# A change to a kernel

A Trainium2 kernel in Tile. Each change is traced through the code before it is run; then its result is given, and at the end why.

## The inputs

From the reference program:

~~~python
D_MODEL = 1024
BATCH = 1
SEQ = 1024
DEPTH = 2
DEC_BATCH = 8
DEC_SEQ = 16
PAST_LEN = 256
CHUNK = 64
HEAD_DIM = 64
N_HEADS_A = 8
BAND_CHUNKS = 8
BAND_PAST = BAND_CHUNKS * CHUNK
MAX_REL = 128
N_HEADS_B = 4
WIDTH_A = N_HEADS_A * HEAD_DIM
WIDTH_B = N_HEADS_B * 2 * HEAD_DIM
ATTN_IN = 3 * WIDTH_A + 3 * WIDTH_B
ATTN_OUT = WIDTH_A + WIDTH_B
CONV_WIDTH = 3
D_FF = -(-8 * D_MODEL // (3 * 256)) * 256
ROPE_THETA = 10000.0
EPS = 1e-6
Q_BLOCK = 128
NEG = -1e30
N_ATTN_LAYERS = (DEPTH + 1) // 2
N_CONV_LAYERS = DEPTH // 2
kernel_name = "chunk_stream_hybrid_band_diff_conv"
_drawn_inputs = setup_inputs
def setup_inputs(seed: int = 0) -> dict:
    key = jax.random.key(seed)
    ks = jax.random.split(key, 32)
    f = jnp.float32
    a_past = min(BAND_PAST, PAST_LEN)
    nrm = lambda k, shape, scale: jax.random.normal(k, shape, f) * scale
    return {
        'x_prompt': nrm(ks[0], (BATCH, SEQ, D_MODEL), 1.0),
        'x_sample': nrm(ks[1], (DEC_BATCH, DEC_SEQ, D_MODEL), 1.0),
        'cache_a_k': nrm(ks[2], (N_ATTN_LAYERS, DEC_BATCH, a_past, N_HEADS_A, HEAD_DIM), 1.0),
        'cache_a_v': nrm(ks[3], (N_ATTN_LAYERS, DEC_BATCH, a_past, N_HEADS_A, HEAD_DIM), 1.0),
        'cache_b_k': nrm(ks[4], (N_ATTN_LAYERS, DEC_BATCH, PAST_LEN, N_HEADS_B, 2, HEAD_DIM), 1.0),
        'cache_b_v': nrm(ks[5], (N_ATTN_LAYERS, DEC_BATCH, PAST_LEN, N_HEADS_B, 2 * HEAD_DIM), 1.0),
        'state_conv': nrm(ks[6], (N_CONV_LAYERS, DEC_BATCH, CONV_WIDTH - 1, D_MODEL), 1.0),
        'norm_mix': 1.0 + nrm(ks[7], (DEPTH, D_MODEL), 0.02),
        'norm_ffn': 1.0 + nrm(ks[8], (DEPTH, D_MODEL), 0.02),
        'norm_final': 1.0 + nrm(ks[9], (D_MODEL,), 0.02),
        'w_attn_in': nrm(ks[10], (N_ATTN_LAYERS, D_MODEL, ATTN_IN), D_MODEL ** -0.5),
        'w_attn_out': nrm(ks[11], (N_ATTN_LAYERS, ATTN_OUT, D_MODEL), ATTN_OUT ** -0.5),
        'rel_bias': nrm(ks[12], (N_ATTN_LAYERS, N_HEADS_A, 2 * MAX_REL + 1), 0.1),
        'lambda_q1': nrm(ks[13], (N_ATTN_LAYERS, HEAD_DIM), 0.1),
        'lambda_k1': nrm(ks[14], (N_ATTN_LAYERS, HEAD_DIM), 0.1),
        'lambda_q2': nrm(ks[15], (N_ATTN_LAYERS, HEAD_DIM), 0.1),
        'lambda_k2': nrm(ks[16], (N_ATTN_LAYERS, HEAD_DIM), 0.1),
        'subln_g': 1.0 + nrm(ks[17], (N_ATTN_LAYERS, 2 * HEAD_DIM), 0.02),
        'w_conv_in': nrm(ks[18], (N_CONV_LAYERS, D_MODEL, 3 * D_MODEL), D_MODEL ** -0.5),
        'conv_w': nrm(ks[19], (N_CONV_LAYERS, CONV_WIDTH, D_MODEL), CONV_WIDTH ** -0.5),
        'w_conv_out': nrm(ks[20], (N_CONV_LAYERS, D_MODEL, D_MODEL), D_MODEL ** -0.5),
        'w_ffn_gate': nrm(ks[21], (DEPTH, D_MODEL, D_FF), D_MODEL ** -0.5),
        'w_ffn_up': nrm(ks[22], (DEPTH, D_MODEL, D_FF), D_MODEL ** -0.5),
        'w_ffn_down': nrm(ks[23], (DEPTH, D_FF, D_MODEL), D_FF ** -0.5),
    }
def setup_inputs(seed=0):
    import zlib
    import numpy as np
    out = dict(_drawn_inputs(seed))
    spreads = {}
    factors = {'norm_ffn': 2.728, 'norm_final': 2.846, 'rel_bias': 7.019, 'subln_g': 3.652}
    for name, (base, spread) in spreads.items():
        noise = np.random.default_rng([zlib.crc32(name.encode()), seed]).standard_normal(out[name].shape)
        drawn = base * np.exp(spread * noise) if base else spread * noise
        out[name] = __import__('jax').numpy.asarray(drawn.astype(out[name].dtype))
    for name, factor in factors.items():
        out[name] = (out[name] * factor).astype(out[name].dtype)
    return out
~~~

## The kernel

This version passes the check below. Parts that the changes do not touch are left out, as marked.

~~~python
import heapq
import math
from contextlib import ExitStack
import numpy as np
import concourse.bass as bass
import concourse.tile as tile
from concourse import mybir
from concourse.masks import make_identity
F32 = mybir.dt.float32
F32R = mybir.dt.float32r
I32 = mybir.dt.int32
AF = mybir.ActivationFunctionType
ALU = mybir.AluOpType
DRAM = bass.MemoryType.DRAM
PSUM = bass.MemoryType.PSUM
P = 128
D = 1024
SEQ = 1024
DB, DS = 8, 16
NS = DB * DS
T = SEQ + NS
NB = 3
BLK = T // NB
KT = D // P
FF = 2816
FT = FF // P
PAST = 256
HD = 64
NHA, NHB = 8, 4
EPS = 1e-6
NEG = -1e30
LAM_INIT = 0.8 - 0.6 * math.exp(-0.0)
NA = 25
CHUNK = 4
PACE = 4.25
LAG = 8
TURN = 6
RBUFS = {"st": 6, "k": 2, "q": 2, "v": 4, "pT": 2, "ot": 2, "kc": 1, "vc": 1, "se": 3, "os": 2, "ks": 1, "qbd": 2, "vn": 1,
         "smask": 1, "bmask": 1, "rb": 3}
GBUFS = ({"bias": 2, "sb": 1, "e": 9}, {"tab": 2, "e": 5})
class Loom:
    def __init__(self):
        self.now, self.n, self.heap = 0, 0, []
    def spawn(self, gen, wait=0):
        self.n += 1
        heapq.heappush(self.heap, (self.now + wait, self.n, gen))
    def step(self):
        self.now += 1
        while self.heap and self.heap[0][0] <= self.now:
            at, n, gen = heapq.heappop(self.heap)
            wait = next(gen, None)
            if wait is not None:
                heapq.heappush(self.heap, (at + wait, n, gen))
    def drain(self):
        while self.heap:
            self.step()
class Banks:
    def __init__(self, tc, name, bufs):
        self.tc, self.name, self.bufs = tc, name, bufs
    def __enter__(self):
        self.stack = ExitStack().__enter__()
        self.pools = {t: self.stack.enter_context(self.tc.tile_pool(name=f"{self.name}{t}", bufs=n, space=PSUM, reuse_waits="tile")) for t, n in self.bufs.items()}
        return self
    def __exit__(self, *a):
        return self.stack.__exit__(*a)
    def tile(self, shape, dt, tag, name):
        return self.pools[tag].tile(shape, dt, tag=tag, name=name)
class K:
    def __init__(self, ctx, tc, i, o):
        self.tc, self.nc, self.i, self.o = tc, tc.nc, i, o
        self.ctx = ctx
        pool = lambda name, bufs, **kw: ctx.enter_context(tc.tile_pool(name=name, bufs=bufs, **kw))
        self.cp = pool("const", 1)
        self.tp = pool("tmp", 2)
        self.dp = pool("scratch", 1, space=DRAM)
        self.n = 0
    def slot(self, name, shape=(P, T), dt=F32):
        self.n += 1
        return self.ap_.tile(list(shape), dt, tag="A", name=f"{name}_{self.n}")
    def tmp(self, name, shape, dt=F32, bufs=2):
        self.n += 1
        return self.tp.tile(list(shape), dt, tag=name, name=f"{name}_{self.n}", bufs=bufs)
    def get(self, tag, name, shape, dt=F32):
        self.n += 1
        pool, bufs = (self.rp, RBUFS[tag]) if tag in RBUFS else (self.gp, self.gbufs[tag])
        return pool.tile(list(shape), dt, tag=tag, name=f"{name}_{self.n}", bufs=bufs)
    def stage(self, name, dt=F32):
        return self.get("rb" if name == "rb" else "st", name, (P, BLK), dt)
    def early(self, name, dt=F32):
        return self.get({"sq": "ot", "ssq": "se", "diag": "pT", "rb": "rb"}[name], name, (P, BLK), dt)
    def small(self, name, dt=F32):
        self.n += 1
        return self.bp.tile([P, BLK], dt, tag=name, name=f"{name}_{self.n}", bufs=4 if name == "rb" else 2)
    def psum(self, pp, tag, shape=(P, BLK)):
        self.n += 1
        return pp.tile(list(shape), F32, tag=tag, name=f"ps_{tag}_{self.n}")
    def consts(self):
        nc, i, cp = self.nc, self.i, self.cp
        self.ident = cp.tile([P, P], F32, name="ident")
        make_identity(nc, self.ident)
        self.ones = cp.tile([P, P], F32, name="ones")
        nc.vector.memset(self.ones, 1.0)
        self.onesr = cp.tile([P, P], F32R, name="onesr")
        nc.vector.tensor_copy(self.onesr, self.ones)
        self.g = cp.tile([P, 5, KT], F32, name="gains")
        nc.sync.dma_start(self.g, i["gains"])
    def weights(self, src):
        nc = self.nc
        self.n += 1
        n = self.n
        raw = self.wp.tile([P, 8, P], F32, tag="wr", name=f"wr_{n}", bufs=2)
        nc.sync.dma_start(raw, src)
        hi = self.wp.tile([P, 8, P], F32R, tag="wh", name=f"wh_{n}", bufs=self.wbufs)
        lo = self.wp.tile([P, 8, P], F32R, tag="wl", name=f"wl_{n}", bufs=self.wbufs)
        nc.scalar.copy(hi, raw)
        nc.vector.tensor_tensor(lo, raw, hi.bitcast(F32), ALU.subtract)
        return hi, lo
    def mm3(self, ps, pairs, step=None):
        nc = self.nc
        n = len(pairs)
        for j, (wh, wl, xh, xl) in enumerate(pairs):
            nc.tensor.matmul(ps, wh, xh, start=(j == 0), stop=False)
            nc.tensor.matmul(ps, wh, xl, start=False, stop=False)
            nc.tensor.matmul(ps, wl, xh, start=False, stop=(j == n - 1))
            if step is not None:
                step()
    def product(self, ps, w, h, c, step=None):
        self.mm3(ps, [(w[0][:, k, :], w[1][:, k, :], h[k][0][:, c], h[k][1][:, c]) for k in range(KT)], step)
    def begin_norm(self, gi, htile, pp, tag, tmp=None, early=False):
        return {"gi": gi, "h": [None] * KT, "rb": [None] * NB, "acc": [None] * NB, "new": htile, "pp": pp, "tag": tag, "tmp": tmp or self.small, "early": early}
    def norm_tile(self, st, m, b, xb):
        nc = self.nc
        c = slice(b * BLK, (b + 1) * BLK)
        if st["new"] is not None:
            if st["h"][m] is None:
                st["h"][m] = (st["new"]("hh"), st["new"]("hl"))
            hi, lo = st["h"][m]
            gs = self.g[:, st["gi"], m:m + 1]
            if st["early"] and m % 2:
                nc.gpsimd.tensor_scalar(hi[:, c], xb, gs, 1.0, ALU.mult, ALU.mult)
            else:
                nc.scalar.activation(hi[:, c], xb, AF.Copy, scale=gs)
            nc.vector.scalar_tensor_tensor(lo[:, c], xb, gs, hi[:, c].bitcast(F32), ALU.mult, ALU.subtract)
        if not st["early"]:
            self.norm_sum(st, m, b, xb)
    def norm_sum(self, st, m, b, xb):
        nc = self.nc
        tp = st["tmp"]
        sq = tp("sq")
        nc.scalar.activation(sq, xb, AF.Square)
        if st["acc"][b] is None:
            st["acc"][b] = sq
        else:
            acc = tp("ssq")
            eng = nc.vector if st["early"] and m % 3 else nc.gpsimd
            eng.tensor_tensor(acc, st["acc"][b], sq, ALU.add)
            st["acc"][b] = acc
        if m == KT - 1:
            ps = self.sums(st["pp"], st["tag"], st["acc"][b])
            r = self.rstd(ps[:, :3], 3, D)
            q = self.spread(st["pp"], st["tag"], r, tp)
            rb = tp("rb")
            nc.scalar.copy(rb, q)
            st["rb"][b] = rb
    def sums(self, pp, tag, sq):
        ps = self.psum(pp, tag)
        for j in range(3):
            self.nc.tensor.matmul(ps[:, j:j + 1], sq[:, j * P:(j + 1) * P], self.ones[:, 0:1], start=True, stop=True)
        return ps
    def rstd(self, sums, n, width):
        nc = self.nc
        ve = nc.vector
        v = self.tmp("rv", (P, n))
        ve.tensor_scalar(v, sums, 1.0 / width, EPS, ALU.mult, ALU.add)
        w = self.tmp("rw", (P, n))
        ve.tensor_scalar(w.bitcast(I32), v.bitcast(I32), 1, None, ALU.logical_shift_right)
        y = self.tmp("ry", (P, n))
        ve.tensor_scalar(y.bitcast(I32), w.bitcast(I32), -1.0, float(0x5F3759DF), ALU.mult, ALU.add)
        t = self.tmp("rt", (P, n))
        for _ in range(3):
            ve.scalar_tensor_tensor(t, y, -0.5, y, ALU.mult, ALU.mult)
            ve.tensor_tensor(t, t, v, ALU.mult)
            ve.scalar_tensor_tensor(y, t, 1.5, y, ALU.add, ALU.mult)
        return y
    def spread(self, pp, tag, r, tp):
        nc = self.nc
        parts = self.tmp("rp", (P, 2, 3), F32R)
        nc.vector.tensor_copy(parts[:, 0], r)
        nc.vector.tensor_tensor(parts[:, 1], r, parts[:, 0].bitcast(F32), ALU.subtract)
        ps = self.psum(pp, tag)
        for p in range(2):
            dg = tp("diag", F32R)
            for j in range(3):
                nc.vector.tensor_scalar(dg[:, j * P:(j + 1) * P], self.ident, parts[:, p, j:j + 1].bitcast(F32), None, ALU.mult)
            nc.tensor.matmul(ps, self.onesr, dg, start=(p == 0), stop=(p == 1))
        return ps
    def accumulate(self, pp, x, y, wsrc, last=None, step=None):
        nc = self.nc
        nk = len(y)
        per = 8 // nk
        cut = [slice(b * BLK, (b + 1) * BLK) for b in range(NB)]
        def one(w, m, b):
            mm = m % per
            ps = self.psum(pp, "g")
            self.mm3(ps, [(w[0][:, mm * nk + k, :], w[1][:, mm * nk + k, :], y[k][0][:, cut[b]], y[k][1][:, cut[b]]) for k in range(nk)], step)
            nc.vector.tensor_tensor(x[m][:, cut[b]], ps, x[m][:, cut[b]], ALU.add)
        if last is None:
            for mg in range(KT // per):
                w = self.weights(wsrc[mg])
                for m in range(mg * per, (mg + 1) * per):
                    for b in range(NB):
                        one(w, m, b)
        else:
            w = [self.weights(wsrc[mg]) for mg in range(KT // per)]
            for b in range(NB):
                for m in range(KT):
                    one(w[m // per], m, b)
                    last(m, b)
    def split(self, src):
        nc = self.nc
        hi = self.slot("sh", dt=F32R)
        lo = self.slot("sl", dt=F32R)
        nc.scalar.copy(hi, src)
        nc.vector.tensor_tensor(lo, src, hi.bitcast(F32), ALU.subtract)
        return hi, lo
    def lam(self):
        nc, i, cp = self.nc, self.i, self.cp
        lt = self.get("st", "lamin", (P, 4, HD))
        src = i["lam"]
        nc.sync.dma_start(lt, bass.AP(src.tensor, src.offset, [[0, P], [HD, 4], [1, HD]]))
        sm = cp.tile([P, 2], F32, name="lamsm")
# ... lines 232 to 235 left out
        lam = cp.tile([P, 1], F32, name="lam")
# ... lines 237 to 239 left out
        pm = cp.tile([P, 2], F32, name="pm")
        nc.sync.dma_start(pm, i["parity"])
        lc = cp.tile([P, 1], F32, name="lamc")
        nc.vector.tensor_scalar(lc, pm[:, 1:2], lam, pm[:, 0:1], ALU.mult, ALU.add)
        self.lamc = lc
        sg = cp.tile([P, 1], F32, name="sublg")
        nc.sync.dma_start(sg, i["subln"])
        gs = cp.tile([P, 1], F32, name="subls")
        nc.vector.tensor_scalar(gs, sg, 1.0 - LAM_INIT, None, ALU.mult)
        self.gsub = gs
    def tables(self, rb):
        nc, i = self.nc, self.i
        t = [self.get("tab", nm, (P, T)) for nm in ("cos", "sin")]
        self.rot = []
        for b in range(NB):
            c = slice(b * BLK, (b + 1) * BLK)
            for z, nm in zip(t, ("cos", "sin")):
                nc.sync.dma_start(z[:, c], i[nm][:, c])
            nc.vector.tensor_tensor(t[0][:, c], t[0][:, c], rb[b], ALU.mult)
            nc.gpsimd.tensor_tensor(t[1][:, c], t[1][:, c], rb[b], ALU.mult)
            self.rot.append((t[0][:, c], t[1][:, c]))
    def project(self, pp, st, g, ft, loom, order, w, banks=""):
        nc, i = self.nc, self.i
        h = st["h"]
        u = {}
        for n, (kind, b) in enumerate(order):
            if kind not in w:
                w[kind] = self.weights(i["w_in"][12 * g + 4 * kind + ft])
            c = slice(b * BLK, (b + 1) * BLK)
            ps = self.psum(pp, (banks + "g" * len(order))[n], (P, 512))[:, :BLK]
            self.product(ps, w[kind], h, c, loom.step)
            rb = st["rb"][b]
            z = self.get("st", "z", (P, BLK))
            np_ = BLK if b < 2 else SEQ - 2 * BLK
            if kind == 2:
                nc.vector.tensor_tensor(z, ps, rb, ALU.mult)
                self.out_v(g, ft, b, z)
                loom.spawn(self.token_v(pp, g, u, b, z), 5)
                continue
            if g == 0:
                nc.vector.tensor_tensor(z, ps, rb, ALU.mult)
            else:
                if self.rot is None:
                    self.tables(st["rb"])
                sw = self.get("st", "sw", (P, BLK))
                for q in range(4):
                    y = (q ^ 1) * 32
                    nc.scalar.copy(sw[q * 32:(q + 1) * 32, :], ps[y:y + 32, :])
                nc.vector.tensor_tensor(z, ps, self.rot[b][0], ALU.mult)
                nc.gpsimd.tensor_tensor(sw, sw, self.rot[b][1], ALU.mult)
                nc.gpsimd.tensor_tensor(z, z, sw, ALU.add)
            hi = self.get("st", "zh", (P, BLK), F32R)
            lo = self.get("st", "zl", (P, BLK), F32R)
            by = 0.125 if kind == 0 else 1.0
            nc.gpsimd.tensor_scalar(hi, z, by, 1.0, ALU.mult, ALU.mult)
            nc.vector.scalar_tensor_tensor(lo, z, by, hi.bitcast(F32), ALU.mult, ALU.subtract)
            pc = slice(b * BLK, b * BLK + np_)
            nc.sync.dma_start(self.qkd[kind][0][g][ft][:, pc], hi[:, :np_].bitcast(F32))
            nc.sync.dma_start(self.qkd[kind][1][g][ft][:, pc], lo[:, :np_].bitcast(F32))
            if kind == 1:
                self.out_k(g, ft, b, z, np_)
# ... lines 301 to 313 left out
    def token_v(self, pp, g, u, b, z):
        pt = self.psum(pp, "t", (P, 512))
        for j in range(3):
            self.nc.tensor.transpose(pt[:, j * P:(j + 1) * P], z[:, j * P:(j + 1) * P], self.ident)
        self.split_v(g, u, b, pt)
        return
        yield
    def out_k(self, g, ft, b, z, np_):
        nc, o = self.nc, self.o
        first = SEQ - 512 if g == 0 else 0
        dst = o["akp" if g == 0 else "bkp"][ft]
        self.out_cols(dst, z, b, np_, first)
        if b == 2:
            nc.sync.dma_start(o["aks" if g == 0 else "bks"][ft], z[:, np_:])
    def out_v(self, g, ft, b, z):
        nc, o = self.nc, self.o
        first = SEQ - 512 if g == 0 else 0
        np_ = BLK if b < 2 else SEQ - 2 * BLK
        self.out_cols(o["avp" if g == 0 else "bvp"][ft], z, b, np_, first)
        if b == 2:
            nc.sync.dma_start(o["avs" if g == 0 else "bvs"][ft], z[:, np_:])
    def out_cols(self, dst, z, b, np_, first):
        a = max(first, b * BLK)
        e = b * BLK + np_
        if e > a:
            self.nc.sync.dma_start(dst[:, a - first:e - first], z[:, a - b * BLK:np_])
# ... lines 340 to 343 left out
        nt = 3 if b < 2 else 2
        k = slice(3 * b, 3 * b + nt)
        src = pt[:, :nt * P].rearrange("p (k f) -> p k f", f=P)
# ... lines 347 to 359 left out
    def load_k(self, g, h):
        nc = self.nc
        ft, rows = h // 2, slice((h % 2) * HD, (h % 2) * HD + HD)
        ks = self.get("k", "k", (P, SEQ), F32R)
        for p in range(2):
            nc.sync.dma_start(ks[p * HD:(p + 1) * HD, :].bitcast(F32), self.qkd[1][p][g][ft, rows, :])
        return ks
    def load_q(self, q, g, h, c):
        nc = self.nc
        ft, rows = h // 2, slice((h % 2) * HD, (h % 2) * HD + HD)
        for p in range(2):
            for half in range(2):
                nc.sync.dma_start(q[half * HD:(half + 1) * HD, p, :].bitcast(F32), self.qkd[0][p][g][ft, rows, c])
    def scores(self, pp, q, ks, qc, bias, i0, lo_t, W):
# ... lines 374 to 398 left out
        return e, rc, n
    def attend(self, pp, loom, g, ft, u):
        nc, i = self.nc, self.i
        if g == 0:
# ... lines 403 to 421 left out
        else:
            ks = [self.load_k(1, 2 * ft + m) for m in range(2)]
            for p in range(4):
# ... lines 425 to 439 left out
                loom.spawn(self.values_b(pp, loom, u["v"], tiles, ft, p), LAG)
    def split_p(self, pt, parts, zero):
        nc = self.nc
        both = self.get("pT", "pT", (P, 2, 512), F32R)
        if zero is not None:
            nc.gpsimd.memset(both[:, :, zero].bitcast(F32), 0.0)
        for c in parts:
            nc.scalar.copy(both[:, 0, c], pt[:, c])
            nc.vector.tensor_tensor(both[:, 1, c], pt[:, c], both[:, 0, c].bitcast(F32), ALU.subtract)
        return both
    def values_a(self, pp, loom, vs, tiles, ft, hh, gr):
        nc = self.nc
        pv = self.psum(pp, "v", (P, 512))
        first = 4 * gr
        fills = ([0], [1], [2, 3]) if gr == 0 else ([4], [3], [5], [2], [1, 6], [0, 7])
        def out(fill, pos, both, last):
            for kt in fill:
                a, z = pos[kt]
# ... lines 458 to 470 left out
        for x_, fill in enumerate(fills):
# ... lines 472 to 491 left out
            yield 4 * PACE / len(fills)
    def values_b(self, pp, loom, v, tiles, h, p):
        nc = self.nc
        vh, vl = v
# ... lines 496 to 509 left out
        for kp in range(p + 1):
# ... lines 511 to 518 left out
            yield 4 * PACE / (p + 1)
    def sample(self, pp, loom, g, ft, u):
        nc, i = self.nc, self.i
        if g == 0:
# ... lines 523 to 528 left out
        for half in range(2):
# ... lines 530 to 577 left out
            else:
                nc.vector.tensor_copy(os_, po[:, :4 * DS].rearrange("p (b t) -> p b t", t=DS))
            nc.sync.dma_start(self.od[g][ft, :, SEQ + half * 64:SEQ + half * 64 + 64], os_.rearrange("p b t -> p (b t)"))
            yield 8 * PACE - LAG - TURN
    def subln(self, pp, h):
        nc = self.nc
        for b in range(NB):
            c = slice(b * BLK, (b + 1) * BLK)
            o = self.get("st", "ob", (P, BLK))
            nc.sync.dma_start(o, self.od[1][h][:, c])
            sq = self.get("st", "osq", (P, BLK))
            nc.scalar.activation(sq, o, AF.Square)
            yield 11
            ps = self.sums(pp, "t", sq)
            r = self.rstd(ps[:, :3], 3, 2 * HD)
            yield 12
            q = self.spread(pp, "t", r, self.stage)
            nc.vector.scalar_tensor_tensor(o, o, self.gsub, q, ALU.mult, ALU.mult)
            nc.sync.dma_start(self.on[h][:, c], o)
    def attention(self, c):
        nc, i, tc = self.nc, self.i, self.tc
        dp = self.dp
        qk = lambda nm, w: dp.tile([4, P, w], F32, name=nm)
        self.qkd = [[[qk(f"s{kind}{p}{g}", SEQ) for g in range(2)] for p in range(2)] for kind in range(2)]
        self.od = [qk(f"o{g}", T) for g in range(2)]
        self.on = qk("on", T)
        self.rot = None
        loom = Loom()
        right = ExitStack()
        pool = lambda st_, name, **kw: st_.enter_context(tc.tile_pool(name=name, bufs=1, reuse_waits="tile", **kw))
        self.wp = pool(right, "w1", side="right")
        self.wbufs = 2
        self.rp = pool(right, "attn", side="right")
        pp = right.enter_context(Banks(tc, "ps1", {"g": 2, "s": 3, "t": 2, "v": 1}))
        group = ExitStack()
        hst = ExitStack()
        hp = pool(hst, "h1")
        def new(name):
            self.n += 1
            return hp.tile([P, T], F32R, tag="h", name=f"{name}_{self.n}", bufs=2 * KT)
        st = self.begin_norm(0, new, pp, "t", self.early, early=True)
# ... lines 619 to 637 left out
        def switch():
            group.close()
            self.gp, self.gbufs = pool(group, "attn0", side="right"), GBUFS[0]
            return
            yield
        plain = [(kind, b) for kind in (1, 0, 2) for b in range(NB)]
        for g in (1, 0):
            for ft in range(4):
                order = plain
                if g == 1 and ft == 0:
                    order = [(kind, b) for b in range(NB) for kind in (1, 0)] + plain[6:]
                u = self.project(pp, st, g, ft, loom, order, w0, "ggsssv" if w0 else "")
                w0 = {}
                start = 1
                if g == 0:
                    start = (20, 15, 8, 1)[ft]
                    if ft == 0:
                        loom.spawn(switch(), 20)
                loom.spawn(self.attend(pp, loom, g, ft, u), start)
                loom.spawn(self.sample(pp, loom, g, ft, u), start + 3)
                if g == 1:
                    loom.spawn(self.subln(pp, ft), 108)
        hst.close()
        self.xp = pool(c, "x")
        x = []
        for m in range(KT):
            self.n += 1
            x.append(self.xp.tile([P, T], F32, tag=f"x{m}", name=f"x_{self.n}"))
        ys = ExitStack()
        yp = pool(ys, "y1")
        yB = []
        for h in range(4):
            self.n += 1
            hi = yp.tile([P, T], F32R, tag="y", name=f"yh_{self.n}", bufs=8)
            lo = yp.tile([P, T], F32R, tag="y", name=f"yl_{self.n}", bufs=8)
            for b in range(NB):
                cc = slice(b * BLK, (b + 1) * BLK)
                o = self.get("st", "on", (P, BLK))
                nc.sync.dma_start(o, self.on[h][:, cc])
                nc.scalar.copy(hi[:, cc], o)
                nc.vector.tensor_tensor(lo[:, cc], o, hi[:, cc].bitcast(F32), ALU.subtract)
            yB.append((hi, lo))
        for m in range(KT):
            nc.sync.dma_start(x[m], i["xT"][m])
        self.accumulate(pp, x, yB, i["w_aoB"][0], step=loom.step)
        loom.drain()
        ys.close()
        group.close()
        right.close()
        return x
    def mix_out(self, pp, new, x):
        nc, i = self.nc, self.i
        y = []
        for ft in range(4):
            t = self.slot("o")
            nc.sync.dma_start(t, self.od[0][ft])
            y.append(self.split(t))
        self.accumulate(pp, x, y[:2], i["w_aoA"][0])
        st = self.begin_norm(1, new, pp, "n")
        self.accumulate(pp, x, y[2:], i["w_aoA"][1], lambda m, b: self.norm_tile(st, m, b, x[m][:, b * BLK:(b + 1) * BLK]))
        return st
    def ffn(self, pp, li, x, st, last):
        nc, i = self.nc, self.i
        h = st["h"]
        groups = [list(range(a, min(a + CHUNK, FT))) for a in range(0, FT, CHUNK)]
        for c, fts in enumerate(groups):
            ys = []
            for f in fts:
                wg = self.weights(i["w_gu"][li, f, 0])
                wu = self.weights(i["w_gu"][li, f, 1])
                yh = self.slot("yh", dt=F32R)
                yl = self.slot("yl", dt=F32R)
                for b in range(NB):
                    cs = slice(b * BLK, (b + 1) * BLK)
                    pg = self.psum(pp, "g")
                    self.product(pg, wg, h, cs)
                    pu = self.psum(pp, "g")
                    self.product(pu, wu, h, cs)
                    rb = st["rb"][b]
                    tg = self.small("tg")
                    nc.vector.tensor_tensor(tg, pg, rb, ALU.mult)
                    nc.scalar.activation(tg, tg, AF.Silu)
                    tu = self.small("tu")
                    nc.vector.tensor_tensor(tu, pu, rb, ALU.mult)
                    nc.vector.tensor_tensor(tu, tg, tu, ALU.mult)
                    nc.scalar.copy(yh[:, cs], tu)
                    nc.vector.tensor_tensor(yl[:, cs], tu, yh[:, cs].bitcast(F32), ALU.subtract)
                ys.append((yh, yl))
            self.accumulate(pp, x, ys, i["w_down"][li][c], last if c == len(groups) - 1 else None)
    def conv(self, pp, x, st, last):
        nc, i, o = self.nc, self.i, self.o
        W = SEQ + 2
        SW = DS + 2
        h, rb = st["h"], st["rb"]
        tok = lambda z: z.rearrange("p (b t) -> p b t", t=DS)
        cuts = [slice(b * BLK, (b + 1) * BLK) for b in range(NB)]
        fts = 0
        for nk, wsrc in ((4, i["w_cout4"]), (2, i["w_cout2a"]), (2, i["w_cout2b"])):
            ys = []
            for f in range(fts, fts + nk):
                def product(kind, b):
                    ps = self.psum(pp, "g")
                    self.product(ps, w[kind], h, cuts[b])
                    return ps
                cc = self.slot("cc")
                w = {}
                w[1] = self.weights(i["w_cin"][8 + f])
                for b in range(NB):
                    nc.vector.tensor_tensor(cc[:, cuts[b]], product(1, b), rb[b], ALU.mult)
                w[2] = self.weights(i["w_cin"][16 + f])
                xi = self.slot("xi", (P, W + DB * SW))
                xp = xi[:, :W]
                xs = xi[:, W:].rearrange("p (b t) -> p b t", t=SW)
                nc.gpsimd.memset(xp[:, 0:2], 0.0)
                nc.sync.dma_start(xs[:, :, 0:2], i["cstate"][f])
                for b in range(NB):
                    nc.vector.tensor_tensor(cc[:, cuts[b]], product(2, b), cc[:, cuts[b]], ALU.mult)
                    a = b * BLK
                    n = BLK if b < 2 else SEQ - a
                    nc.gpsimd.tensor_tensor(xp[:, 2 + a:2 + a + n], cc[:, a:a + n], rb[b][:, :n], ALU.mult)
                    if b == 2:
                        nc.gpsimd.tensor_tensor(xs[:, :, 2:], tok(cc[:, SEQ:]), tok(rb[b][:, n:]), ALU.mult)
                nc.sync.dma_start(o["cp"][f], xp[:, SEQ:SEQ + 2])
                nc.sync.dma_start(o["cs"][f], xs[:, :, DS:DS + 2])
                cv = cc
                cvs = tok(cv[:, SEQ:])
                tap = [self.cw[:, j, f:f + 1] for j in range(3)]
                nc.gpsimd.tensor_scalar(cv[:, :SEQ], xp[:, 2:], tap[2], 1.0, ALU.mult, ALU.mult)
                nc.gpsimd.tensor_scalar(cvs, xs[:, :, 2:], tap[2], 1.0, ALU.mult, ALU.mult)
                for j in (1, 0):
                    nc.vector.scalar_tensor_tensor(cv[:, :SEQ], xp[:, j:j + SEQ], tap[j], cv[:, :SEQ], ALU.mult, ALU.add)
                    nc.vector.scalar_tensor_tensor(cvs, xs[:, :, j:j + DS], tap[j], cvs, ALU.mult, ALU.add)
                for b in range(NB):
                    nc.gpsimd.tensor_tensor(cv[:, cuts[b]], cv[:, cuts[b]], rb[b], ALU.mult)
                w[0] = self.weights(i["w_cin"][f])
                for b in range(NB):
                    nc.vector.tensor_tensor(cv[:, cuts[b]], product(0, b), cv[:, cuts[b]], ALU.mult)
                ys.append(self.split(cv))
            fts += nk
            self.accumulate(pp, x, ys, wsrc, last if fts == KT else None)
    def run(self):
        nc, i, o, tc = self.nc, self.i, self.o, self.tc
        self.consts()
        c = self.ctx.enter_context(ExitStack())
        x = self.attention(c)
        with ExitStack() as c:
            pool = lambda name, **kw: c.enter_context(tc.tile_pool(name=name, bufs=1, reuse_waits="tile", **kw))
            self.ap_ = c.enter_context(tc.tile_pool(name="acts", bufs=NA, reuse_waits="tile"))
            self.wp = pool("w2", side="right")
            self.bp = pool("blk", side="right")
            self.wbufs = 3
            pp = c.enter_context(Banks(tc, "ps2", {"g": 7, "n": 1}))
            new = lambda name: self.slot(name, dt=F32R)
            col = lambda t, b: t[:, b * BLK:(b + 1) * BLK]
            self.cw = self.tmp("convw", (P, 3, KT), bufs=1)
            nc.sync.dma_start(self.cw, i["convw"])
            st1 = self.mix_out(pp, new, x)
            st2 = self.begin_norm(2, new, pp, "n")
            self.ffn(pp, 0, x, st1, lambda m, b: self.norm_tile(st2, m, b, col(x[m], b)))
            st3 = self.begin_norm(3, new, pp, "n")
            self.conv(pp, x, st2, lambda m, b: self.norm_tile(st3, m, b, col(x[m], b)))
            st4 = self.begin_norm(4, None, pp, "n")
            def final(m, b):
                self.norm_tile(st4, m, b, col(x[m], b))
                if m == KT - 1:
                    for mm in range(KT):
                        xb = col(x[mm], b)
                        nc.vector.scalar_tensor_tensor(xb, xb, self.g[:, 4, mm:mm + 1], st4["rb"][b], ALU.mult, ALU.mult)
                        nc.sync.dma_start(col(o["yT"][mm], b), xb)
            self.ffn(pp, 1, x, st3, final)
def layouts(inp):
    a = {k: np.asarray(v) for k, v in inp.items()}
    c = np.ascontiguousarray
    cat = np.concatenate
    d = {}
    x = cat([a["x_prompt"].reshape(SEQ, D), a["x_sample"].reshape(NS, D)], 0)
    d["xT"] = c(x.T).reshape(KT, P, T)
    col = lambda v: v.reshape(KT, P).T
    d["gains"] = c(np.stack([col(a["norm_mix"][0]), col(a["norm_ffn"][0]), col(a["norm_mix"][1]), col(a["norm_ffn"][1]), col(a["norm_final"])], 1))
    d["convw"] = c(np.stack([col(a["conv_w"][0, j]) for j in range(3)], 1))
    w = a["w_attn_in"][0]
    d["w_in"] = c(w.reshape(KT, P, 24, P).transpose(2, 1, 0, 3))
    def acc(wm, nk):
        k = wm.shape[0] // P
        per = 8 // nk
        z = wm.reshape(k // nk, nk, P, KT // per, per, P)
        return c(z.transpose(0, 3, 2, 4, 1, 5)).reshape(k // nk, KT // per, P, 8, P)
    d["w_aoA"] = acc(a["w_attn_out"][0][:512], 2)
    d["w_aoB"] = acc(a["w_attn_out"][0][512:], 4)
    d["w_cout4"] = acc(a["w_conv_out"][0][:512], 4)[0]
    d["w_cout2a"] = acc(a["w_conv_out"][0][512:768], 2)[0]
    d["w_cout2b"] = acc(a["w_conv_out"][0][768:], 2)[0]
    d["w_cin"] = c(a["w_conv_in"][0].reshape(KT, P, 24, P).transpose(2, 1, 0, 3))
    gu = np.stack([a["w_ffn_gate"], a["w_ffn_up"]], 1)
    d["w_gu"] = c(gu.reshape(2, 2, KT, P, FT, P).transpose(0, 4, 1, 3, 2, 5))
    d["w_down4"] = np.stack([acc(a["w_ffn_down"][l][:2560], 4) for l in range(2)])
    d["w_down2"] = np.stack([acc(a["w_ffn_down"][l][2560:], 2) for l in range(2)])
    tab = a["rel_bias"][0]
    def rel(off, nq, nk):
        return tab[:, np.clip(off + np.arange(nq)[:, None] - np.arange(nk)[None, :], -128, 128) + 128]
    d["bias_p"] = c(rel(512, P, 640))
    old, new = rel(PAST, DS, PAST), rel(0, DS, DS)
    rows = lambda z: z.reshape(4, 1, 2, DS, -1).repeat(4, 1).reshape(4, P, -1)
    old, new = rows(old), rows(np.tile(new, (1, 1, DB)))
    d["bias_s"] = c(cat([new[:, :, :P], old, new[:, :, :P]], 2))
    off = np.where(np.arange(P)[:, None] // 32 == np.arange(P)[None, :] // DS, 0.0, NEG).astype(np.float32)
    m = np.full((P, P), NEG, np.float32)
    sm = [m.copy(), m.copy()]
    sm[0][:, :64] = off[:, :64]
    sm[1][:, 64:] = off[:, :64]
    d["smask"] = c(cat([sm[0], np.zeros((P, PAST), np.float32), sm[1]], 1))
    d["lam"] = c(np.stack([a["lambda_q1"][0], a["lambda_k1"][0], a["lambda_q2"][0], a["lambda_k2"][0]]))
    d["subln"] = c(a["subln_g"][0].reshape(P, 1))
    par = (np.arange(P) // DS) % 2
    d["parity"] = c(np.stack([1 - par, par], 1).astype(np.float32))
    pos = cat([np.arange(SEQ), np.tile(PAST + np.arange(DS), DB)]).astype(np.float32)
    inv = (np.float32(10000.0) ** (-np.arange(32, dtype=np.float32) / np.float32(32))).astype(np.float32)
    ang = (pos[None, :] * inv[:, None]).astype(np.float32)
    d["cos"] = c(np.tile(np.cos(ang), (4, 1)).astype(np.float32))
    s = np.sin(ang).astype(np.float32)
    d["sin"] = c(cat([-s, s, -s, s], 0))
    ck = [a["cache_a_k"][0].reshape(2, 4, PAST, 4, P), a["cache_b_k"][0].reshape(2, 4, PAST, 4, P)]
    d["ck"] = c(np.stack([z.transpose(3, 0, 4, 1, 2) for z in ck]))
    cv = [a["cache_a_v"][0].reshape(2, 4, 2, P, 4, P), a["cache_b_v"][0].reshape(2, 4, 2, P, 4, P)]
    d["cv"] = c(np.stack([z.transpose(4, 0, 3, 1, 2, 5) for z in cv]))
    d["cstate"] = c(a["state_conv"][0].transpose(2, 0, 1).reshape(KT, P, DB, 2))
    return d
OUTS = {
# ... lines 866 to 882 left out
def kernel(**inputs):
# ... lines 884 to 889 left out
    for name, a in d.items():
        arrays[f"in_{name}"] = a
        i[name] = nc.dram_tensor(f"in_{name}", a.shape, mybir.dt.from_np(a.dtype), kind="ExternalInput").ap()
    for name, shape in OUTS.items():
        o[name] = nc.dram_tensor(f"out_{name}", shape, F32, kind="ExternalOutput").ap()
# ... lines 895 to 901 left out
~~~

## The check

Each version is built for the chip and then run in the instruction-level simulator with its race detector on. The run must end, and the outputs must be finite and agree with the reference within bounds. A version can fail by a data race, a semaphore race, a deadlock, NaN or inf, wrong values, a read of memory that it has not written, or a refusal by the build. The simulator fills memory that was never written with NaN and refuses most reads of bytes that still belong to an earlier tile. Tile gives a tile its slot at its first write; tiles of one tag take their slots in the order in which the code first writes them, while other ready work may be reordered; a deadlock over slots is found when the kernel is built.

## Change 1, to the kernel above

~~~diff
--- before.py
+++ after.py
@@ -30,7 +30,7 @@
 EPS = 1e-6
 NEG = -1e30
 LAM_INIT = 0.8 - 0.6 * math.exp(-0.0)
-NA = 25
+NY = 8
 CHUNK = 4
 PACE = 4.25
 LAG = 8
@@ -74,9 +74,10 @@
         self.tp = pool("tmp", 2)
         self.dp = pool("scratch", 1, space=DRAM)
         self.n = 0
+        self.late = []
     def slot(self, name, shape=(P, T), dt=F32):
         self.n += 1
-        return self.ap_.tile(list(shape), dt, tag="A", name=f"{name}_{self.n}")
+        return self.yp.tile(list(shape), dt, tag="y", name=f"{name}_{self.n}", bufs=NY)
     def tmp(self, name, shape, dt=F32, bufs=2):
         self.n += 1
         return self.tp.tile(list(shape), dt, tag=name, name=f"{name}_{self.n}", bufs=bufs)
@@ -90,7 +91,7 @@
         return self.get({"sq": "ot", "ssq": "se", "diag": "pT", "rb": "rb"}[name], name, (P, BLK), dt)
     def small(self, name, dt=F32):
         self.n += 1
-        return self.bp.tile([P, BLK], dt, tag=name, name=f"{name}_{self.n}", bufs=4 if name == "rb" else 2)
+        return self.bp.tile([P, BLK], dt, tag=name, name=f"{name}_{self.n}", bufs={"rb": 4, "nv": 1, "nt": 1}.get(name, 2))
     def psum(self, pp, tag, shape=(P, BLK)):
         self.n += 1
         return pp.tile(list(shape), F32, tag=tag, name=f"ps_{tag}_{self.n}")
@@ -124,6 +125,10 @@
             nc.tensor.matmul(ps, wl, xh, start=False, stop=(j == n - 1))
             if step is not None:
                 step()
+        for late in self.late:
+            late[0] -= 1
+        while self.late and self.late[0][0] <= 0:
+            self.late.pop(0)[1]()
     def product(self, ps, w, h, c, step=None):
         self.mm3(ps, [(w[0][:, k, :], w[1][:, k, :], h[k][0][:, c], h[k][1][:, c]) for k in range(KT)], step)
     def begin_norm(self, gi, htile, pp, tag, tmp=None, early=False):
@@ -152,31 +157,55 @@
             st["acc"][b] = sq
         else:
             acc = tp("ssq")
-            eng = nc.vector if st["early"] and m % 3 else nc.gpsimd
+            eng = nc.vector if (st["early"] and m % 3) or (st["new"] is None and m == KT - 1) else nc.gpsimd
             eng.tensor_tensor(acc, st["acc"][b], sq, ALU.add)
             st["acc"][b] = acc
         if m == KT - 1:
-            ps = self.sums(st["pp"], st["tag"], st["acc"][b])
-            r = self.rstd(ps[:, :3], 3, D)
+            if st["early"]:
+                self.norm_narrow(st, b)()
+            elif st["new"] is not None:
+                self.norm_wide(st, b)
+            elif b < NB - 1:
+                self.late.append([3, lambda: self.late.append([6, self.norm_narrow(st, b)])])
+            else:
+                while self.late:
+                    self.late.pop(0)[1]()
+                self.norm_narrow(st, b)()
+    def norm_narrow(self, st, b):
+        tp = st["tmp"]
+        ps = self.sums(st["pp"], st["tag"], st["acc"][b])
+        r = self.rstd(ps[:, :3], D, *[self.tmp(t, (P, 3)) for t in "vty"])
+        def rest():
             q = self.spread(st["pp"], st["tag"], r, tp)
-            rb = tp("rb")
-            nc.scalar.copy(rb, q)
-            st["rb"][b] = rb
+            rb = st["rb"][b] = tp("rb")
+            self.nc.scalar.copy(rb, q)
+            if "then" in st:
+                st["then"](b, q, rb)
+        return rest
+    def norm_wide(self, st, b):
+        nc = self.nc
+        tp = st["tmp"]
+        acc = st["acc"][b]
+        hi, lo = tp("part", F32R), tp("part", F32R)
+        nc.scalar.copy(hi, acc)
+        nc.vector.tensor_tensor(lo, acc, hi.bitcast(F32), ALU.subtract)
+        st["rb"][b] = tp("rb")
+        def rest():
+            ps = self.psum(st["pp"], st["tag"])
+            nc.tensor.matmul(ps, self.onesr, hi, start=True, stop=False)
+            nc.tensor.matmul(ps, self.onesr, lo, start=False, stop=True)
+            self.rstd(ps, D, tp("nv"), tp("nt"), st["rb"][b])
+        self.late.append([4, rest])
     def sums(self, pp, tag, sq):
         ps = self.psum(pp, tag)
         for j in range(3):
             self.nc.tensor.matmul(ps[:, j:j + 1], sq[:, j * P:(j + 1) * P], self.ones[:, 0:1], start=True, stop=True)
         return ps
-    def rstd(self, sums, n, width):
-        nc = self.nc
-        ve = nc.vector
-        v = self.tmp("rv", (P, n))
+    def rstd(self, sums, width, v, t, y):
+        ve = self.nc.vector
         ve.tensor_scalar(v, sums, 1.0 / width, EPS, ALU.mult, ALU.add)
-        w = self.tmp("rw", (P, n))
-        ve.tensor_scalar(w.bitcast(I32), v.bitcast(I32), 1, None, ALU.logical_shift_right)
-        y = self.tmp("ry", (P, n))
-        ve.tensor_scalar(y.bitcast(I32), w.bitcast(I32), -1.0, float(0x5F3759DF), ALU.mult, ALU.add)
-        t = self.tmp("rt", (P, n))
+        ve.tensor_scalar(t.bitcast(I32), v.bitcast(I32), 1, None, ALU.logical_shift_right)
+        ve.tensor_scalar(y.bitcast(I32), t.bitcast(I32), -1.0, float(0x5F3759DF), ALU.mult, ALU.add)
         for _ in range(3):
             ve.scalar_tensor_tensor(t, y, -0.5, y, ALU.mult, ALU.mult)
             ve.tensor_tensor(t, t, v, ALU.mult)
@@ -194,14 +223,14 @@
                 nc.vector.tensor_scalar(dg[:, j * P:(j + 1) * P], self.ident, parts[:, p, j:j + 1].bitcast(F32), None, ALU.mult)
             nc.tensor.matmul(ps, self.onesr, dg, start=(p == 0), stop=(p == 1))
         return ps
-    def accumulate(self, pp, x, y, wsrc, last=None, step=None):
+    def accumulate(self, pp, x, y, wsrc, last=None, step=None, banks="g"):
         nc = self.nc
         nk = len(y)
         per = 8 // nk
         cut = [slice(b * BLK, (b + 1) * BLK) for b in range(NB)]
         def one(w, m, b):
             mm = m % per
-            ps = self.psum(pp, "g")
+            ps = self.psum(pp, banks[(m * NB + b) % len(banks)], (P, 512))[:, :BLK]
             self.mm3(ps, [(w[0][:, mm * nk + k, :], w[1][:, mm * nk + k, :], y[k][0][:, cut[b]], y[k][1][:, cut[b]]) for k in range(nk)], step)
             nc.vector.tensor_tensor(x[m][:, cut[b]], ps, x[m][:, cut[b]], ALU.add)
         if last is None:
@@ -262,6 +291,7 @@
         nc, i = self.nc, self.i
         h = st["h"]
         u = {}
+        tag = "e" if banks else "st"
         for n, (kind, b) in enumerate(order):
             if kind not in w:
                 w[kind] = self.weights(i["w_in"][12 * g + 4 * kind + ft])
@@ -269,7 +299,7 @@
             ps = self.psum(pp, (banks + "g" * len(order))[n], (P, 512))[:, :BLK]
             self.product(ps, w[kind], h, c, loom.step)
             rb = st["rb"][b]
-            z = self.get("st", "z", (P, BLK))
+            z = self.get(tag, "z", (P, BLK))
             np_ = BLK if b < 2 else SEQ - 2 * BLK
             if kind == 2:
                 nc.vector.tensor_tensor(z, ps, rb, ALU.mult)
@@ -281,7 +311,7 @@
             else:
                 if self.rot is None:
                     self.tables(st["rb"])
-                sw = self.get("st", "sw", (P, BLK))
+                sw = self.get(tag, "sw", (P, BLK))
                 for q in range(4):
                     y = (q ^ 1) * 32
                     nc.scalar.copy(sw[q * 32:(q + 1) * 32, :], ps[y:y + 32, :])
@@ -589,8 +619,8 @@
             nc.scalar.activation(sq, o, AF.Square)
             yield 11
             ps = self.sums(pp, "t", sq)
-            r = self.rstd(ps[:, :3], 3, 2 * HD)
-            yield 12
+            r = self.rstd(ps[:, :3], 2 * HD, *[self.tmp(t, (P, 3)) for t in "vty"])
+            yield 16
             q = self.spread(pp, "t", r, self.stage)
             nc.vector.scalar_tensor_tensor(o, o, self.gsub, q, ALU.mult, ALU.mult)
             nc.sync.dma_start(self.on[h][:, c], o)
@@ -658,44 +688,36 @@
                 if g == 1:
                     loom.spawn(self.subln(pp, ft), 108)
         hst.close()
-        self.xp = pool(c, "x")
         x = []
+        xp = pool(c, "x")
         for m in range(KT):
-            self.n += 1
-            x.append(self.xp.tile([P, T], F32, tag=f"x{m}", name=f"x_{self.n}"))
-        ys = ExitStack()
-        yp = pool(ys, "y1")
-        yB = []
-        for h in range(4):
-            self.n += 1
-            hi = yp.tile([P, T], F32R, tag="y", name=f"yh_{self.n}", bufs=8)
-            lo = yp.tile([P, T], F32R, tag="y", name=f"yl_{self.n}", bufs=8)
-            for b in range(NB):
-                cc = slice(b * BLK, (b + 1) * BLK)
-                o = self.get("st", "on", (P, BLK))
-                nc.sync.dma_start(o, self.on[h][:, cc])
-                nc.scalar.copy(hi[:, cc], o)
-                nc.vector.tensor_tensor(lo[:, cc], o, hi[:, cc].bitcast(F32), ALU.subtract)
-            yB.append((hi, lo))
+            x.append(xp.tile([P, T], F32, tag=f"x{m}", name=f"x_{m}"))
+        self.yp = pool(c, "y")
+        def heads(src, which):
+            out = []
+            for h in which:
+                hi, lo = self.slot("oh", dt=F32R), self.slot("ol", dt=F32R)
+                for b in range(NB):
+                    cc = slice(b * BLK, (b + 1) * BLK)
+                    t = self.get("st", "o", (P, BLK))
+                    nc.sync.dma_start(t, src[h][:, cc])
+                    nc.scalar.copy(hi[:, cc], t)
+                    nc.vector.tensor_tensor(lo[:, cc], t, hi[:, cc].bitcast(F32), ALU.subtract)
+                out.append((hi, lo))
+            return out
+        y0 = heads(self.on, (0, 1))
         for m in range(KT):
             nc.sync.dma_start(x[m], i["xT"][m])
-        self.accumulate(pp, x, yB, i["w_aoB"][0], step=loom.step)
+        y1 = heads(self.on, (2, 3))
+        self.accumulate(pp, x, y0, i["w_ao"][2], step=loom.step)
+        y0 = heads(self.od[0], (0, 1))
+        self.accumulate(pp, x, y1, i["w_ao"][3], step=loom.step)
         loom.drain()
-        ys.close()
+        y1 = heads(self.od[0], (2, 3))
+        self.accumulate(pp, x, y0, i["w_ao"][0], banks="gs")
         group.close()
         right.close()
-        return x
-    def mix_out(self, pp, new, x):
-        nc, i = self.nc, self.i
-        y = []
-        for ft in range(4):
-            t = self.slot("o")
-            nc.sync.dma_start(t, self.od[0][ft])
-            y.append(self.split(t))
-        self.accumulate(pp, x, y[:2], i["w_aoA"][0])
-        st = self.begin_norm(1, new, pp, "n")
-        self.accumulate(pp, x, y[2:], i["w_aoA"][1], lambda m, b: self.norm_tile(st, m, b, x[m][:, b * BLK:(b + 1) * BLK]))
-        return st
+        return x, y1
     def ffn(self, pp, li, x, st, last):
         nc, i = self.nc, self.i
         h = st["h"]
@@ -732,7 +754,7 @@
         tok = lambda z: z.rearrange("p (b t) -> p b t", t=DS)
         cuts = [slice(b * BLK, (b + 1) * BLK) for b in range(NB)]
         fts = 0
-        for nk, wsrc in ((4, i["w_cout4"]), (2, i["w_cout2a"]), (2, i["w_cout2b"])):
+        for nk, wsrc in ((2, i["w_cout"][z]) for z in range(4)):
             ys = []
             for f in range(fts, fts + nk):
                 def product(kind, b):
@@ -779,32 +801,40 @@
         nc, i, o, tc = self.nc, self.i, self.o, self.tc
         self.consts()
         c = self.ctx.enter_context(ExitStack())
-        x = self.attention(c)
+        x, y = self.attention(c)
         with ExitStack() as c:
-            pool = lambda name, **kw: c.enter_context(tc.tile_pool(name=name, bufs=1, reuse_waits="tile", **kw))
-            self.ap_ = c.enter_context(tc.tile_pool(name="acts", bufs=NA, reuse_waits="tile"))
-            self.wp = pool("w2", side="right")
-            self.bp = pool("blk", side="right")
+            pool = lambda name, **kw: c.enter_context(tc.tile_pool(name=name, bufs=1, side="right", reuse_waits="tile", **kw))
+            self.wp = pool("w2")
             self.wbufs = 3
+            self.bp = pool("blk")
+            hp = pool("h2")
             pp = c.enter_context(Banks(tc, "ps2", {"g": 7, "n": 1}))
-            new = lambda name: self.slot(name, dt=F32R)
             col = lambda t, b: t[:, b * BLK:(b + 1) * BLK]
+            def new(name):
+                self.n += 1
+                return hp.tile([P, T], F32R, tag="h", name=f"{name}_{self.n}", bufs=2 * KT)
             self.cw = self.tmp("convw", (P, 3, KT), bufs=1)
             nc.sync.dma_start(self.cw, i["convw"])
-            st1 = self.mix_out(pp, new, x)
+            st1 = self.begin_norm(1, new, pp, "n")
+            self.accumulate(pp, x, y, i["w_ao"][1], lambda m, b: self.norm_tile(st1, m, b, col(x[m], b)))
             st2 = self.begin_norm(2, new, pp, "n")
             self.ffn(pp, 0, x, st1, lambda m, b: self.norm_tile(st2, m, b, col(x[m], b)))
             st3 = self.begin_norm(3, new, pp, "n")
             self.conv(pp, x, st2, lambda m, b: self.norm_tile(st3, m, b, col(x[m], b)))
             st4 = self.begin_norm(4, None, pp, "n")
-            def final(m, b):
-                self.norm_tile(st4, m, b, col(x[m], b))
-                if m == KT - 1:
-                    for mm in range(KT):
-                        xb = col(x[mm], b)
-                        nc.vector.scalar_tensor_tensor(xb, xb, self.g[:, 4, mm:mm + 1], st4["rb"][b], ALU.mult, ALU.mult)
-                        nc.sync.dma_start(col(o["yT"][mm], b), xb)
-            self.ffn(pp, 1, x, st3, final)
+            def final(b, q, rb):
+                for m in (6, 7, 0, 1, 2, 3, 4, 5):
+                    xb = col(x[m], b)
+                    g = self.g[:, 4, m:m + 1]
+                    if m > 5:
+                        nc.gpsimd.tensor_scalar(xb, xb, g, 1.0, ALU.mult, ALU.mult)
+                        nc.gpsimd.tensor_tensor(xb, xb, rb, ALU.mult)
+                    else:
+                        nc.vector.scalar_tensor_tensor(xb, xb, g, q, ALU.mult, ALU.mult)
+                    nc.sync.dma_start(col(o["yT"][m], b), xb)
+            st4["then"] = final
+            last = lambda m, b: self.norm_tile(st4, m, b, col(x[m], b))
+            self.ffn(pp, 1, x, st3, last)
 def layouts(inp):
     a = {k: np.asarray(v) for k, v in inp.items()}
     c = np.ascontiguousarray
@@ -822,11 +852,8 @@
         per = 8 // nk
         z = wm.reshape(k // nk, nk, P, KT // per, per, P)
         return c(z.transpose(0, 3, 2, 4, 1, 5)).reshape(k // nk, KT // per, P, 8, P)
-    d["w_aoA"] = acc(a["w_attn_out"][0][:512], 2)
-    d["w_aoB"] = acc(a["w_attn_out"][0][512:], 4)
-    d["w_cout4"] = acc(a["w_conv_out"][0][:512], 4)[0]
-    d["w_cout2a"] = acc(a["w_conv_out"][0][512:768], 2)[0]
-    d["w_cout2b"] = acc(a["w_conv_out"][0][768:], 2)[0]
+    d["w_ao"] = acc(a["w_attn_out"][0], 2)
+    d["w_cout"] = acc(a["w_conv_out"][0], 2)
     d["w_cin"] = c(a["w_conv_in"][0].reshape(KT, P, 24, P).transpose(2, 1, 0, 3))
     gu = np.stack([a["w_ffn_gate"], a["w_ffn_up"]], 1)
     d["w_gu"] = c(gu.reshape(2, 2, KT, P, FT, P).transpose(0, 4, 1, 3, 2, 5))
~~~

### Trace

1. The diff, hunk by hunk.
 - Constants: `NA = 25` goes, `NY = 8` arrives.
 - `slot`: tag "A" of `acts` becomes tag "y" of `self.yp`, 8 buffers. `self.late` is a new list.
 - `small`: "nv" and "nt" get one buffer; "rb" keeps four, the others two.
 - `mm3`: after its matmuls it counts down every entry of `self.late` and runs those at zero.
 - `norm_sum`: three endings, `norm_narrow` (early or final norm) and `norm_wide` (norms 1 to 3), most of them deferred.
 - `rstd`: the caller passes `v`, `t`, `y`; `w` is merged into `t`.
 - `accumulate`: a `banks` string picks the PSUM tag, shape (P, 512) cut to 384 columns.
 - `project`: `z` and `sw` take tag "e" in the first projection.
 - `subln`: yield 12 becomes 16; new tmp tags.
 - `attention`: `heads` fills y tiles; four accumulates with nk = 2; returns `x, y1`.
 - `conv`: four groups of two instead of 4, 2, 2.
 - `run`: pools move right, `h2` is separate, the final scaling becomes `st4["then"]`.
 - `layouts`: `w_ao` and `w_cout` replace five arrays.

2. Space in the second phase, in bytes per partition. Now: w2 holds (2+3+3)·4096 = 32,768. blk holds sq 2, ssq 2, part 2, nv 1, nt 1, rb 4, tg 2, tu 2, diag 2 = 18·1536 = 27,648. h2 holds 16·4608 = 73,728; x holds 36,864. The largest "y" tile is `xi`, (1026+144)·4 = 4680, padded to 4704, times 8 = 37,632. The sum is 208,640. Before: 25·4704 + 36,864 + 32,768 + 14·1536 = 208,736. The new total is 96 bytes smaller, and tmp drops from four small `rstd` tags to three, so this phase closes. In the attention phase y may be 768 bytes larger than the old `y1`; the attn shapes are partly left out, so that total cannot be formed.

3. Weights. `acc(w_attn_out, 2)` has k = 8, per = 4, shape (4, 2, P, 8, P). Index [2] covers rows 512 to 767, the B heads 0 and 1, which `heads(self.on, (0, 1))` supplies; [3] is B heads 2 and 3; [0] and [1] take `od[0]`. Index `mm * nk + k` matches the (per, nk) order. `w_cout[z]` covers f = 2z and 2z+1. All match.

4. Are `on` and `od[0]` written before `heads` reads them? Each projection makes 9·8 = 72 loom steps, so 576 after eight. `subln` for ft = 3 starts at 288+108 = 396 and takes 3·27 = 81 steps, to 477. `heads(self.on, ...)` stands after 576. `heads(self.od[0], (0, 1))` stands at about 624; the ft = 1 attention starts at 432+15 = 447 and runs four value groups of about 17 steps plus lag, near 540. `attend`, `values_a` and `sample` are partly left out, so that end is an estimate with wide margin. The (2, 3) read follows `loom.drain()`.

5. Does `yield 16` starve tag "st"? One `subln` now takes 81 steps while the next starts 72 later, so for nine steps two `o` and one `sq` are held, three of six slots. A projection step peaks at `z, hi, lo`, three, since `sw` is dead after the add. The old 23-step hold already outlived six later "st" tiles, so slots come from a free pool, not a ring. The next `sums` is at 83, after the last spread at 81, so two buffers of `y` suffice too.

6. "e" tiles in the first projection: `tables` takes "tab" from `self.gp` in the same call with no pool opened between, so `self.gp` exists. 1536 bytes should not enlarge the tag; the exact "e" shape is in left-out lines.

7. y slots. Attention uses 4 + 4, then 4 after the accumulate that reads the first four, and 4 more after the accumulate that reads the second four. An `ffn` chunk uses 4·2 = 8, freed by its accumulate. In `conv` a pair uses cc, xi, sh, sl twice, and cc and xi die within each f. Each wait is met by earlier code. The banks "gs" alternate existing ps1 tags, and `loom.drain()` has run.

8. `rstd` aliasing: `t` holds the shifted integer, `y` is formed from it, then `t` is overwritten in the loop after that read. In `norm_wide`, `ps` is read once into "nv"; VectorE may read PSUM, with one PSUM input. The pair `hi, lo` through `onesr` gives the sum on every partition. `final` reads `q` from PSUM only on VectorE, and GpSimd uses `rb` and SBUF, as the Trainium skill's PSUM page requires.

9. Deferred writes. `st["rb"][b] = tp("rb")` makes the tile at once, but its only writer is `self.rstd(ps, D, tp("nv"), tp("nt"), st["rb"][b])` inside `rest`, queued by `self.late.append([4, rest])`. Is every reader after the fourth following `mm3`?
 For b = 0 and b = 1, eight `mm3` calls of the next block's `one` follow, so `rest` runs at the fourth. For b = 2 the append happens in `last(7, 2)`, after the final `mm3` of the accumulate, so the count of 4 falls on the next phase.

10. Norm 1 and norm 3 lead into `ffn`: b = 0 makes two products (4 to 2), reads `rb[0]`; b = 1 makes two more (2 to 0), where `rest` writes `rb[2]`; b = 2 then reads it. This order is right.

11. Norm 2 leads into `conv`. The first readers are `for b in range(NB): nc.vector.tensor_tensor(cc[:, cuts[b]], product(1, b), rb[b], ALU.mult)`, one product per block. At f = 0: `product(1, 0)` takes the count to 3, reads `rb[0]`; `product(1, 1)` to 2, reads `rb[1]`; `product(1, 2)` to 1, then the multiply reads `rb[2]`. `rest` runs only at the end of `product(2, 0)`, the fourth call.
 Does another `mm3` fall between? `weights` makes none, `slot` makes none, and norm 2's accumulate has ended. `self.late` is not flushed; only the final norm's branch does that. So the multiply names a tile that no earlier instruction wrote.

12. Consequence. Tile orders by code order, so it cannot place the later `rstd` ahead of this read; it sees the later write as a write after a read. The tile gets its slot only at that later first write. The read thus meets bytes that are unwritten for this tile, or still an older "rb" tile's (four slots; norm 1's three held some). It does not depend on the schedule.

13. The remaining deferral: the final norm queues [3] then [6] for b < 2, nine of each next block's calls plus the flush at b = 2, which runs `norm_narrow` in order before the last block. A callback that appends during the flush is itself popped by the `while`. That closes.

14. Weighing: the certain fault is the read of `rb[2]` at f = 0 in `conv`, one `mm3` ahead of its only write. The attention-phase space is merely possible. The forecast is a read of memory not written for that tile, which the builder might instead report as a refusal.

Verdict before the run: it reads memory that it has not written, or goes out of bounds (chance of passing: 4 in 100).

### Result

The version read memory that it had not written, or went out of bounds.

~~~text
RuntimeError: Attempt to read data for sbuf tensor rb_2707_15499 (id: 2039) accessed memory that's potentially conflicting with
  - rb_2081_9007 (line 94, 
~~~

## Trying a fix

Step 11 found this. By name counts, `rb_2707` is norm 2's `rb[2]`; `rb_2081`, made at line 94, is norm 1's `rb[1]`, the third oldest of four slots' users. The message is cut there. The deferred write must run within three `mm3` calls; one changed count serves every wide norm.

~~~diff
--- before.py
+++ after.py
@@ -196,5 +196,5 @@
             nc.tensor.matmul(ps, self.onesr, lo, start=False, stop=True)
             self.rstd(ps, D, tp("nv"), tp("nt"), st["rb"][b])
-        self.late.append([4, rest])
+        self.late.append([3, rest])
     def sums(self, pp, tag, sq):
         ps = self.psum(pp, tag)
~~~

With 3, `rest` runs at the end of `product(1, 2)`, before the multiply that takes its result and `rb[2]`. In `ffn` it runs between `pg` and `pu` of b = 1, still ahead of `rb[2]`. Blocks 0 and 1 end inside the eight following calls. No tile or byte is added, and `rest` calls no `mm3`. The remaining risk is a fault later in `conv` or in the final norm that this one hid. Chance of passing: 86 in 100.

The patched version passed the check.

The run confirms that a count of 3 writes `rb[2]` before its first reader in each phase that follows a wide norm; it was not run on a chip. The patch cures the fault and gives up one `mm3` call of the deferral. `conv` is left no call to spare; its first loop could be mended instead.

"the third oldest of four slots' users" is false: norm 1's `rb[1]` is the oldest of the four.

## Why change 1 failed

The rule comes from the code and the message: a tile must be written in code order before it is read. Before the change `norm_sum` made and wrote `rb` at m = KT - 1, ahead of the code of any later phase, so no reader could come first. On a chip (not run) the multiply would use an older scale: wrong values.

The trace in hindsight. The forecast was right. Steps 9 and 11 decided it.

Step 13 is false: "nine of each next block's calls". A block makes eight `mm3` calls, KT of them. For b = 0 the ninth call is the first of block 2; for b = 1 the first three calls of block 2 precede the new entry, five more run, and the flush does the rest. Step 1 is also wrong to put four accumulates in `attention`: it makes three there, and the fourth, on `w_ao[1]`, stands in `run`.

The message settles step 12's open choice: the bytes belonged to an older "rb" tile rather than being unwritten.

Steps 4 and 6 leaned on left-out lines, and step 2 could form no attention-phase total; the patched version leaves all of that as it was, and it passed.

To carry over. When a tile's only write is deferred by a count of later calls, count those calls up to the first reader in every phase that can follow, the one with the fewest calls per reader above all.
